# A change to a kernel

A Trainium2 kernel in raw Bass. Each change is traced through the code before it is run; then its result is given, and at the end why.

## The inputs

From the reference program:

~~~python
D_MODEL = 1024
BATCH = 1
SEQ = 256
DEPTH = 2
N_HEADS_MLA = 8
MLA_QK_NOPE = 64
MLA_QK_ROPE = 32
MLA_V = 64
MLA_Q_RANK = 768
MLA_KV_RANK = 256
MLA_QK = MLA_QK_NOPE + MLA_QK_ROPE
N_HEADS_SB = 8
SB_HEAD = 64
N_HEADS_MOBA = 8
MOBA_HEAD = 64
MOBA_BLOCK = 256
MOBA_TOPK = 3
MOBA_Q_CHUNK = 32
Q_BLOCK = 128
ROPE_THETA = 500000.0
PARTIAL_ROPE_DIM = MOBA_HEAD // 4
D_FF = 4 * D_MODEL
N_BRANCH = 3
EPS = 1e-6
NEG_INF = -1e30
W_MLA = N_HEADS_MLA * MLA_V
W_SB = N_HEADS_SB * SB_HEAD
W_MOBA = N_HEADS_MOBA * MOBA_HEAD
IN_SPLITS = (MLA_Q_RANK, MLA_KV_RANK, MLA_QK_ROPE, 3 * W_SB, 3 * W_MOBA, N_BRANCH * D_MODEL)
D_IN = sum(IN_SPLITS)
SPLIT_POINTS = [int(v) for v in np.cumsum(IN_SPLITS)[:-1]]
GRID_W = 64
CTX_LEN = 256
D_MIX = D_MODEL
W_F = D_MIX // 4
W_ATT = D_MIX // 4
W_CONV = D_MIX // 4
W_POOL = D_MIX // 4
HEAD_DIM = 64
N_HEADS = W_ATT // HEAD_DIM
N_KV_HEADS = N_HEADS // 2
GQA = N_HEADS // N_KV_HEADS
KV_DIM = N_KV_HEADS * HEAD_DIM
F_HEADS = 4
def setup_inputs(seed=0):
    out = dict(first_inputs(seed))
    for name, value in second_inputs(seed + 1).items():
        if name != "x":
            out[name + "_2"] = value
    return out
def setup_inputs(seed=0):
    import zlib
    import numpy as np
    out = dict(_drawn_inputs(seed))
    spreads = {}
    factors = {'norm1_g': 4.847,
     'q_norm_g': 8.0,
     'kv_norm_g': 8.0,
     'final_norm_g': 2.745,
     'ctx_2': 6.793,
     'b_mod_2': 2.819,
     'q_gain_2': 28.794,
     'k_gain_2': 29.594,
     'conv_b_2': 43.37,
     'pool_scale_2': 4.818}
    for name, (base, spread) in spreads.items():
        noise = np.random.default_rng([zlib.crc32(name.encode()), seed]).standard_normal(out[name].shape)
        drawn = base * np.exp(spread * noise) if base else spread * noise
        out[name] = __import__('jax').numpy.asarray(drawn.astype(out[name].dtype))
    for name, factor in factors.items():
        out[name] = (out[name] * factor).astype(out[name].dtype)
    return out
~~~

## The kernel

This version passes the check below. Parts that the changes do not touch are left out, as marked.

~~~python
# ... lines 1 to 5 stand in the diff
F32 = mybir.dt.float32
F32R = mybir.dt.float32r
BF16 = mybir.dt.bfloat16
I32 = mybir.dt.int32
ACT = mybir.ActivationFunctionType
ALU = mybir.AluOpType
AX_X = mybir.AxisListType.X
LN_EXP = "natural_log_exp_and_others"
P = 128
D = 1024
KT = D // P
S = 256
TT = S // P
DEPTH = 2
HD = 64
HALF = 16
EPS = 1e-6
NEG = -1e30
THETA = 500000.0
CW = 256
# ... lines 26 to 36 left out
HEAD_SCALE = 1.0 / 8.0
SBQ, SBK, SBV, QL, CKV, KPE = 0, 2, 4, 6, 9, 10
MBQ, MBK, MBV, UQ, UQ_PE, UKV = 11, 13, 15, 17, 19, 20
GB, WSB, GC, WMB, GA, WMLA, WOUT, FF = 21, 25, 27, 31, 33, 37, 39, 43
FF_ORDER = [("up", 0), ("up", 1), ("down", 0), ("up", 2), ("down", 1), ("up", 3), ("down", 2), ("down", 3)]
FF_STEPS = [(kind, q, c) for kind, q in FF_ORDER for c in range(4)]
N_CHUNKS = FF + len(FF_STEPS)
# ... lines 44 to 98 left out
RING = [sum(units_of(i % N_CHUNKS) for i in range(g)) for g in range(DEPTH * N_CHUNKS + 1)]
DONE = [sum(max(1, units_of(i % N_CHUNKS)) for i in range(g)) for g in range(DEPTH * N_CHUNKS + 1)]
UP_NO = {FF + i: 4 * q + c for i, (kind, q, c) in enumerate(FF_STEPS) if kind == "up"}
DOWN_END = {q: FF + i + 1 for i, (kind, q, c) in enumerate(FF_STEPS) if kind == "down" and c == 3}
NORM1, NORM_Q, NORM_KV, NORM2 = range(4)
K_IDENT, K_ONES, K_COL = 0, P, 2 * P
COL_EPS, COL_INV_MLA, COL_SGN_MLA, COL_INV_MB, COL_SGN_MB, COL_TINY = range(6)
# ... lines 106 to 145 left out
class Links:
    def __init__(self, engine, sem):
        self.engine, self.sem, self.n = engine, sem, 0
    def __call__(self, instruction):
        self.n += 1
        instruction.then_inc(self.sem, 1)
        self.engine.wait_ge(self.sem, self.n)
# ... lines 153 to 163 left out
        self.sem, self.left = sem, left
def reach(engine, counted, n):
    engine.wait_ge(counted.sem, counted.left + n)
class Memory:
    def __init__(self, nc, stack, tag):
        self.nc, self.stack, self.tag, self.sems = nc, stack, tag, []
    def sb(self, name, shape, dt=F32):
        return self.stack.enter_context(self.nc.sbuf_tensor(f"{self.tag}_{name}", shape, dt))
    def bank(self, name):
        return self.stack.enter_context(self.nc.psum_tensor(f"{self.tag}_{name}", [P, 512], F32))
    def sem(self, name):
        s = self.stack.enter_context(self.nc.semaphore(f"{self.tag}_{name}"))
        self.sems.append(s)
        return s
def layers(nc, a, keep, out):
    with ExitStack() as stack:
# ... lines 180 to 193 left out
        sq = m.sb("sq", [P, KT, S])
# ... lines 195 to 222 left out
        turned_rows, var = small[:, 14 * S:16 * S], small[:, 16 * S:17 * S]
        rstd = small[:, 17 * S + 8:18 * S + 8]
# ... lines 225 to 241 left out
        dense = [m.bank(f"dense{i}") for i in range(2)]
        misc = m.bank("misc")
        s_bank = [m.bank(f"s{i}") for i in range(2)]
        t_bank = [m.bank(f"t{i}") for i in range(2)]
# ... lines 246 to 250 left out
        acc = [s_bank[0], s_bank[1], t_bank[0], o_bank]
        rows_ps = misc
        ssq = {n: (t_bank[1] if n in (NORM1, NORM2) else misc)[:, 0:S] for n in (NORM1, NORM_Q, NORM_KV, NORM2)}
# ... lines 254 to 257 left out
        evacuated = [m.sem(f"evacuated{i}") for i in range(2)]
# ... lines 259 to 261 left out
            m.sem(n) for n in ("pos_ready", "pos_spread", "ang_ready", "sin_ready", "table_ready"))
# ... lines 263 to 268 stand in the diff
        ident, ones = k[:, K_IDENT:K_IDENT + P], k[:, K_ONES:K_ONES + P]
        tri, past = k[:, K_TRI:K_TRI + P], k[:, K_PAST:K_PAST + P]
        eps_col = k[:, K_COL + COL_EPS:K_COL + COL_EPS + 1]
# ... lines 272 to 275 left out
        place, before, came = {}, {}, [[] for _ in raw]
# ... lines 277 to 331 left out
        def view(t, j):
            nk, nc_ = shape_of(j)
            return t[:, 0:nk * nc_].rearrange("p (k c) -> p k c", k=nk)
        def half_columns(g, half):
            nk, nc_ = shape_of(g % N_CHUNKS) if g < DEPTH * N_CHUNKS else (KT, CW)
# ... lines 337 to 358 left out
        def wait_evacuated(engine, u):
            engine.wait_ge(evacuated[u % 2], u // 2 + 1)
# ... lines 361 to 404 left out
        def fold(dve, unit):
# ... lines 406 to 410 left out
            else:
                older = FOLDED[FOLDED.index(unit) - 1]
                dve.wait_ge(unit_folded, FOLDED.index(unit))
# ... lines 414 to 423 stand in the diff
        full2 = area_a.rearrange("p (k t) -> p k t", k=KT)
# ... lines 425 to 439 left out
        x_rstd = area[:, 19 * S:20 * S]
# ... lines 441 to 449 left out
        ctx_rstd = rstd2[:, 0, S:2 * S]
# ... lines 451 to 460 left out
        ctx_ssq, both_ssq, x_ssq = dense[0][:, 0:S], misc[:, 0:S], t_bank[1][:, 0:S]
        blk = k[:, K_BLK:K_BLK + P]
        tiny_col = k[:, K_COL + COL_TINY:K_COL + COL_TINY + 1]
# ... lines 464 to 467 left out
        ctx_turned, ctx_copied, ctx_squared, ctx_summed, ctx_guess, ctx_used, ctx_full_ready, ctx_hi_made, ctx_low_made = (
            m.sem(n) for n in ("ctx_turned", "ctx_copied", "ctx_squared", "ctx_summed", "ctx_guess", "ctx_used",
                               "ctx_full_ready", "ctx_hi_made", "ctx_low_made"))
        x2_ready, x_squared, both_summed, both_guess, both_used, x_summed, x_guess, x_used, x_scaled = (
# ... lines 472 to 532 left out
        def turn_tensor_behind(pe, step):
            pairs = {29: (0,), 30: (1,), 31: (2, 3)}.get(step, ())
            for i in pairs:
# ... lines 536 to 538 left out
                for t in (2 * i, 2 * i + 1):
                    last = pe.matmul(both_ssq, gains[:, t, :], x_sq[:, t, :], start=t == 0, stop=t == KT - 1)
            if step == 31:
                last.then_inc(both_summed, 1)
# ... lines 543 to 549 stand in the diff
                    act.activation(xc[:, 2 * i:2 * i + 2, :], turn_tiles[i], ACT.Copy).then_inc(ctx_copied, 1)
            if step == CTX_TURN + 1:
                act.wait_ge(ctx_copied, 4)
                for t in range(0, KT, 2):
# ... lines 554 to 560 stand in the diff
                act.wait_ge(x2_ready, i + 1)
                act.activation(x_sq[:, 2 * i:2 * i + 2, :], keep.x[:, 2 * i:2 * i + 2, :], ACT.Square).then_inc(x_squared, 1)
            if step == CTX_LOW:
                for t in range(KT):
                    act.wait_ge(ctx_full_ready, t + 1)
                    act.activation(h2_hi[:, t, S:2 * S], full2[:, t, S:2 * S], ACT.Identity,
                                   bias=keep.mod2[:, 0, t, 1:2]).then_inc(ctx_hi_made, 1)
        def turn_vector(dve, link, step, low_free):
            if step == 0:
                dve.wait_ge(cols2_ready, 1)
                link(dve.tensor_tensor(gain_sq[:], final_g, final_g, ALU.mult))
                dve.tensor_scalar(gain_sq[:], gain_sq[:], EPS, None, ALU.add).then_inc(gain_ready, 1)
            if step == CTX_TURN:
# ... lines 574 to 579 left out
                for s in range(2):
                    last = dve.scalar_tensor_tensor(out=amp2[:, s, :], in0=keep.mod2[:, 0, 8:16, s], scalar=1.0,
                                                    in1=cols2[:, 0, R2_NORM:R2_NORM + KT], op0=ALU.add, op1=ALU.mult)
# ... lines 583 to 590 stand in the diff
                    dve.scalar_tensor_tensor(out=full2[:, t, S:2 * S], in0=xc[:, t, :], scalar=amp2[:, 1, t:t + 1],
                                             in1=ctx_rstd, op0=ALU.mult, op1=ALU.mult).then_inc(ctx_full_ready, 1)
            if step == CTX_LOW:
                low_free()
                for t in range(KT):
                    dve.wait_ge(ctx_full_ready, t + 1)
                    dve.wait_ge(ctx_hi_made, t + 1)
                    dve.scalar_tensor_tensor(out=h2_lo[:, t, S:2 * S], in0=full2[:, t, S:2 * S],
                                             scalar=keep.mod2[:, 0, t, 1:2], in1=h2_hi[:, t, S:2 * S].bitcast(F32),
                                             op0=ALU.add, op1=ALU.subtract).then_inc(ctx_low_made, 1)
        def ctx_free(pe, n):
            pe.wait_ge(ctx_used, 1)
# ... lines 603 to 607 left out
        def second(l, before):
            ctx_out = l < DEPTH - 1
            T = 2 * S if ctx_out else S
# ... lines 611 to 628 left out
            squared, ssq2_done, rstd2_guess, ssq2_used, x_full, x_hi, x_low, c_hi, c_low = (
                Counted(second_sems[n], SECOND_COUNTS[n] * l) for n in ("squared", "ssq2_done", "rstd2_guess", "ssq2_used", "x_full", "x_hi", "x_low",
                                           "c_hi", "c_low"))
# ... lines 632 to 745 left out
            def tensor(pe):
# ... lines 747 to 751 left out
                def products(n, outs, first=None):
                    c = chunk_no[n]
                    for t in range(KT):
                        if t % 4 == 0:
                            wait_low2(pe, l, c, t // 4)
                        if first:
                            reach(pe, *first(t))
                        for i, (out, still, moving) in enumerate(outs):
                            pe.matmul(out, still[0](t), moving[0](t), start=t == i == 0, stop=False,
                                      skip_group_check=True)
                            pe.matmul(out, still[0](t), moving[1](t), start=False, stop=False, skip_group_check=True)
                            last = pe.matmul(out, still[1](t), moving[0](t), start=False, stop=t == KT - 1,
                                             skip_group_check=True)
                        if t == 3 and n == last_unit[c]:
                            last.then_inc(half2_used, 1)
                    return last
# ... lines 768 to 952 left out
                    next_squares((2, 3), range(SEQ2))
# ... lines 954 to 960 stand in the diff
                            act.wait_ge(half2_used, l * N_CHUNKS2 + c2 + 1)
                        else:
                            reach(act, unit2_done, last_unit[c2] + 1)
# ... lines 964 to 970 stand in the diff
                    for i in range(2):
                        reach(act, max2_ready, 2 * n + i + 1)
                        act.activation(prob2[i][:, 0:w], s_bank[i][:, 0:w], ACT.Exp, bias=nmax2[:, i:i + 1],
                                       accum_out=psums2[:, i:i + 1]).then_inc(exp2_ready.sem, 1)
                def after_by_keys(n):
                    w = 2 * S - jobs[n][0] * S
                    for i in range(2):
                        reach(act, second2_done, 2 * n + i + 1)
                        act.activation(prob2_t[i][:, 0:w], t_bank[i][:, 0:w], ACT.Copy).then_inc(prob2_t_ready.sem, 1)
# ... lines 980 to 988 left out
                def evacuate(n):
# ... lines 990 to 997 left out
                    elif name == "k":
                        act.activation(qk[:, 2, :], bank[:], ACT.Copy)
                        act.activation(qk_sq[:, 2, :], bank[:], ACT.Square).then_inc(done.sem, 1)
                    elif name == "v":
                        act.activation(v_features, bank[:], ACT.Copy).then_inc(done.sem, 1)
                    elif name in silu:
# ... lines 1004 to 1006 left out
                        act.activation(z, z, ACT.Ln, bias=one_col).then_inc(silu_soft.sem, 1)
# ... lines 1008 to 1010 left out
                    elif name == "fourier_head":
# ... lines 1012 to 1014 left out
                    else:
                        dst = {"uf": uf, "cb": cb, "cc": cc, "pool_mean": dt, "fourier_seq": yf}[name]
# ... lines 1017 to 1028 stand in the diff
                        reach(act, x_full, t + 1)
                        act.activation(h2_hi[:, t, 0:S], full2[:, t, 0:S], ACT.Identity, bias=mod[:, t, 0:1]).then_inc(
                            x_hi.sem, 1)
                def ctx_high():
                    for t in range(KT):
                        if t < KT // 2:
                            reach(act, x_full, KT + t + 1)
                            act.activation(h2_hi[:, t, S:2 * S], full2[:, t, S:2 * S], ACT.Identity,
                                           bias=mod[:, t, 1:2]).then_inc(c_hi.sem, 1)
                        else:
                            reach(act, context_ready, t - KT // 2 + 1)
                            act.activation(h2_hi[:, t, S:2 * S], full2[:, t, S:2 * S], ACT.Copy).then_inc(c_hi.sem, 1)
                if l == 0:
# ... lines 1042 to 1048 stand in the diff
                    x_high()
                    ctx_high()
                for n in range(len(todo)):
                    for i, stage in job_stages(n):
                        if stage == 2:
# ... lines 1054 to 1097 left out
            def gpsimd(pool):
# ... lines 1099 to 1103 left out
                if l:
                    reach(pool, x_full, KT + 1)
                    for t in range(KT // 2, KT, 2):
# ... lines 1107 to 1109 left out
                        for i in (t, t + 1):
                            pool.tensor_scalar(full2[:, i, S:2 * S], full2[:, i, S:2 * S], amp2[:, 1, i:i + 1],
                                               mod[:, i, 1:2], ALU.mult, ALU.add).then_inc(context_ready.sem, 1)
                for n in range(len(todo)):
# ... lines 1114 to 1123 left out
                    for half in range(2):
                        if new and low_by_pool(new[0], half):
# ... lines 1126 to 1135 stand in the diff
                    for t in range(KT):
                        dve.scalar_tensor_tensor(out=full2[:, t, 0:S], in0=keep.x[:, t, :], scalar=amp2[:, 0, t:t + 1],
                                                 in1=x_rstd, op0=ALU.mult, op1=ALU.mult).then_inc(x_full.sem, 1)
# ... lines 1139 to 1145 left out
                def ctx_lows():
                    for t in range(KT):
                        reach(dve, c_hi, t + 1)
                        out, whole, hi = h2_lo[:, t, S:2 * S], full2[:, t, S:2 * S], h2_hi[:, t, S:2 * S].bitcast(F32)
# ... lines 1150 to 1157 left out
                def head_norm(i):
                    r_, q = rstd_of(i), group_view(qk, i)
# ... lines 1160 to 1259 left out
                def scale_x(t):
                    dve.scalar_tensor_tensor(out=keep.x[:, t, :], in0=keep.x[:, t, :], scalar=final_g[:, t:t + 1],
# ... lines 1262 to 1285 stand in the diff
                    x_lows()
                    ctx_lows()
                for n in range(len(todo)):
                    for i, stage in job_stages(n):
                        if stage == 0:
# ... lines 1291 to 1316 left out
        def layer(l, next_x_ready, following=None):
            base = l * N_CHUNKS
            cols, mod = all_cols[:, l, :], all_mod[:, l, :]
            sq_ready, sq_added, ssq_done, rstd_guess, ssq_used, full_ready, h_hi_made, h_ready = (
                Counted(first_sems[n], FIRST_COUNTS[n] * l) for n in ("sq_ready", "sq_added", "ssq_done", "rstd_guess", "ssq_used", "full_ready", "h_hi_made", "h_ready"))
# ... lines 1322 to 1334 left out
            def tensor(pe):
                def products(j, outs, nk, first=None, frees=True, start=True, stop=True):
                    for t in range(nk):
                        if 2 * t in (0, nk):
                            pe.wait_ge(lo_made, 2 * (base + j) + 1 + (t > 0))
                        if first is not None:
                            reach(pe, *first(t))
                        for n, (out, still, moving) in enumerate(outs):
                            pe.matmul(out, still[0](t), moving[0](t), start=start and t == n == 0, stop=False,
                                      skip_group_check=True)
                            pe.matmul(out, still[0](t), moving[1](t), start=False, stop=False,
                                      skip_group_check=True)
                            last = pe.matmul(out, still[1](t), moving[0](t), start=False,
                                             stop=stop and t == nk - 1, skip_group_check=True)
                        if frees and 2 * t + 2 == nk:
                            last.then_inc(half_used, 1)
                    return last
# ... lines 1352 to 1375 left out
                def sum_squares(norm):
# ... lines 1377 to 1382 stand in the diff
                def latent_squares(norm):
                    lo, hi = (0, 2) if norm == NORM_Q else (6, 7)
                    reach(pe, sq_added, norm_added(norm))
                    reach(pe, ssq_used, norm)
                    pe.wait_ge(group_kept, groups_before(base + LAT_STEP[norm - NORM_Q]))
# ... lines 1388 to 1390 left out
                def scores(n):
                    branch, pair = n // 4, n % 4
                    q, kk, _ = qkv(branch)
                    if pair == 0:
                        for j in {SB: range(QL), MB: range(MBV, UQ), MLA: ()}[branch]:
                            wait_evacuated(pe, RING[base + j])
                        if branch == MB:
                            reach(pe, rope_done, rope_no[MBV - 1] + 1)
                        if branch == MLA:
                            for e in range(4):
                                wait_evacuated(pe, RING[base + UKV] + e)
# ... lines 1402 to 1417 left out
                    sums = [[(s_bank[i], q[r, pair, :], kk[r, pair, :]) for i, r in enumerate(halves_)]]
# ... lines 1419 to 1461 left out
                def bank_of(u):
                    if u >= 2:
                        wait_evacuated(pe, u - 2)
                    return dense[u % 2]
                def cut(parts_, c):
                    return [lambda t, part=part: part[:, t, c] for part in parts_]
                def two(bank):
                    return bank[:].rearrange("p (m t) -> p m t", m=2)
                def by_features(j, out, w, x, nk, width=P, **options):
                    outs = [(out[:, c, :], cut(w, slice(c * width, (c + 1) * width)), cut(x, slice(0, S)))
                            for c in range(2)]
                    return products(j, outs, nk, **options)
                def lead(j, chunks):
                    at = {i: two(bank_of(RING[base + i])) for i in chunks}
                    w = {i: [view(part[(base + i) % SPLIT], i) for part in (w_hi, w_lo)] for i in chunks}
                    for i in chunks:
                        for t in range(KT):
                            if 2 * t in (0, KT):
                                pe.wait_ge(lo_made, 2 * (base + i) + 1 + (t > 0))
# ... lines 1481 to 1496 left out
                def chunk(j):
# ... lines 1498 to 1505 left out
                    if j in (SBV, SBV + 1, MBV, MBV + 1):
                        out = two(bank_of(u))
                        outs = [(out[:, tt, :], cut(h, slice(tt * P, (tt + 1) * P)), cut(w, slice(0, CW)))
                                for tt in range(TT)]
                        products(j, outs, KT).then_inc(unit_done, 1)
                    elif j == KPE:
                        outs = [(bank_of(u)[:, 0:S], cut(w, slice(0, P)), cut(h, slice(0, S)))]
# ... lines 1513 to 1516 left out
                    elif j == UKV:
                        reach(pe, lat_ready, 8)
                        kv = (lat_hi[:, 6:8, :], lat_lo[:, 6:8, :])
                        for e in range(2):
                            by_features(j, two(bank_of(u + e)), [part[:, :, CW * e:CW * e + CW] for part in w], kv, 2,
                                        frees=False).then_inc(unit_done, 1)
# ... lines 1523 to 1547 left out
                for j in range(N_CHUNKS):
# ... lines 1549 to 1559 left out
                    if l == 0 and j == COLS2_STEP:
                        pe.wait_ge(cols2_in, 16 * (8 * DEPTH + 1))
                        pe.transpose(t_bank[0][:, 0:n_rows2], rows2, k[0:n_rows2, K_IDENT:K_IDENT + n_rows2]).then_inc(
                            cols2_turned, 1)
                    if l == DEPTH - 1:
                        turn_tensor_before(pe, j - FF, dense_free)
# ... lines 1566 to 1577 stand in the diff
                        reach(act, full_ready, 8 * n + t + 1)
                        shift = mod[:, 24 * n + t:24 * n + t + 1]
                        act.activation(h_hi[:, t, :], full[:, t, :], ACT.Identity, bias=shift).then_inc(
                            h_hi_made.sem, 1)
                def latent_high(norm):
                    lo, hi = (0, 6) if norm == NORM_Q else (6, 8)
                    reach(act, lat_scaled, norm - NORM_Q + 1)
                    for t in range(lo, hi):
                        act.activation(lat_hi[:, t, :], lat[:, t, :], ACT.Copy,
                                       scale=cols[:, R_QN + t:R_QN + t + 1]).then_inc(lat_hi_made.sem, 1)
# ... lines 1588 to 1615 left out
                def evacuate(j):
                    if is_out(j) or WOUT <= j < FF or is_down(j):
                        return
                    for e in range(units_of(j)):
# ... lines 1620 to 1623 left out
                        if j < SBV:
                            dst = (sb_q if j < SBK else sb_k)[:, 2 * (j % 2):2 * (j % 2) + 2, :]
                            act.activation(dst, two, ACT.Copy,
                                           scale=HEAD_SCALE if j < SBK else 1.0).then_inc(done, 1)
# ... lines 1628 to 1636 left out
                        elif j < MBV:
                            act.activation(ropes[j][0], two, ACT.Copy,
                                           scale=HEAD_SCALE if j < MBK else 1.0).then_inc(done, 1)
# ... lines 1640 to 1646 left out
                        elif j < WOUT:
                            t = 2 * ((j - GB) % 6)
                            if t == 0 and j > GB:
                                wait_evacuated(act, RING[base + j] - 1)
                            g = gate[:, t:t + 2, :]
                            act.activation(g, two, ACT.Exp, scale=-1.0).then_inc(done, 1)
                            wait_evacuated(act, u)
                            link(act.activation(g, g, ACT.Ln, bias=one_col))
                            act.activation(g, g, ACT.Exp, scale=-1.0).then_inc(gate_ready.sem, 1)
                        else:
# ... lines 1657 to 1661 left out
                            act.activation(relu_sq[n % 2], relu[n % 2], ACT.Square)
                            if c == 0 and q >= 2:
                                act.wait_ge(unit_done, DONE[base + DOWN_END[q - 2]])
# ... lines 1665 to 1672 stand in the diff
                    for half in range(2):
                        split_high(act, 1, half)
# ... lines 1675 to 1681 stand in the diff
                        reach(act, following["x_ready"], j - FF - 28)
                        square_pair(j - FF - 29).then_inc(sq_ready.sem, 1)
                    if j == FF:
                        rstd_start(NORM2, D)
                        h_high(1)
                    for n, stage in pair_stage(j):
# ... lines 1688 to 1701 left out
                                merged_hi.sem, 1)
                    if l == 0 and j == COLS2_STEP:
# ... lines 1704 to 1710 stand in the diff
                    nonlocal added
                    if added:
                        reach(pool, sq_added, added)
                    added += 1
                    pool.tensor_tensor(sq[:, to, :], sq[:, to, :], sq[:, source, :], ALU.add).then_inc(sq_added.sem, 1)
# ... lines 1716 to 1719 left out
                for j in range(N_CHUNKS):
                    if j in (QL + 1, QL + 2):
                        wait_evacuated(pool, RING[base + j - 1])
                        wait_evacuated(pool, RING[base + j])
                        add_squares(slice(0, 2), slice(2 * (j - QL), 2 * (j - QL) + 2))
                    if j == CKV:
                        wait_evacuated(pool, RING[base + j])
                        add_squares(slice(6, 7), slice(7, 8))
                    if j in (WOUT + 2, WOUT + 3):
                        reach(pool, sq_ready, 4 + j - WOUT)
                        add_squares(slice(0, 2), slice(2 * (j - WOUT - 1), 2 * (j - WOUT - 1) + 2))
                    if WMB <= j < GA:
                        for e in range(2):
                            t = 4 * (j - WMB) + 2 * e
                            wait_evacuated(pool, RING[base + j] + e)
                            pool.tensor_tensor(merged[:, t:t + 2, :], merged[:, t:t + 2, :], gated[:, t:t + 2, :],
# ... lines 1736 to 1743 stand in the diff
                    if l or n:
                        rstd_end(norm, D)
                    dve.wait_ge(group_kept, GROUPS.index((l, "ada", 2 * n)) + 1)
                    link(dve.scalar_tensor_tensor(out=amp[:, n, :], in0=mod[:, 24 * n + 8:24 * n + 16], scalar=1.0,
                                                  in1=cols[:, (R_N1, R_N2)[n]:(R_N1, R_N2)[n] + KT], op0=ALU.add,
                                                  op1=ALU.mult))
                    for t in range(KT):
                        dve.scalar_tensor_tensor(out=full[:, t, :], in0=keep.x[:, t, :], scalar=amp[:, n, t:t + 1],
                                                 in1=rstd[:], op0=ALU.mult, op1=ALU.mult).then_inc(full_ready.sem, 1)
# ... lines 1753 to 1821 left out
                def evacuate_out(j, e):
# ... lines 1823 to 1825 left out
                    dve.wait_ge(unit_done, DONE[base + j] + e + 1)
# ... lines 1827 to 1829 left out
                    dve.tensor_tensor(dst[:, t:t + 2, :], gate[:, t:t + 2, :],
                                      dense[u % 2][:].rearrange("p (m t) -> p m t", m=2),
                                      ALU.mult).then_inc(evacuated[u % 2], 1)
                    if first == 2:
                        wait_evacuated(dve, u)
                        dve.tensor_tensor(merged[:, t:t + 2, :], merged[:, t:t + 2, :], gated[:, t:t + 2, :],
                                          ALU.add).then_inc(merge_added.sem, 1)
                def evacuate(j):
                    if j in ropes:
                        rope(j)
# ... lines 1840 to 1846 stand in the diff
                        dve.tensor_tensor(ff_lo[q % 2][:, 2 * c:2 * c + 2, :], relu_sq[n % 2],
                                          ff_hi[q % 2][:, 2 * c:2 * c + 2, :].bitcast(F32),
                                          ALU.subtract).then_inc(ff_ready.sem, 1)
# ... lines 1850 to 1863 stand in the diff
                norm_x(0, NORM1)
# ... lines 1865 to 1867 left out
                for j in range(N_CHUNKS):
                    if j == FF:
# ... lines 1870 to 1897 left out
            return tensor, scalar, gpsimd, vector, dict(sq_ready=sq_ready, ssq_done=ssq_done, rstd_guess=rstd_guess,
                                                        ssq_used=ssq_used, x_ready=x_ready)
# ... lines 1900 to 1907 left out
        sq_ready, ssq_done, rstd_guess, ssq_used, x_ready = (
# ... lines 1909 to 1911 left out
        with nc.Block() as block:
# ... lines 1913 to 2000 left out
            def _(pe):
# ... lines 2002 to 2036 left out
                for stage in second_stages:
                    stage[1](pe)
# ... lines 2039 to 2044 stand in the diff
                act.activation(c_exp, c_ps, ACT.Exp, scale=-1.0).then_inc(c_expd, 1)
                for i in range(4):
                    act.wait_ge(x_turned, i + 1)
                    act.activation(keep.x[:, 2 * i:2 * i + 2, :], x_banks[i][:].rearrange("p (k t) -> p k t", k=2),
                                   ACT.Copy).then_inc(x_ready.sem, 1)
                    act.activation(sq[:, 2 * i:2 * i + 2, :], x_banks[i][:].rearrange("p (k t) -> p k t", k=2),
                                   ACT.Square).then_inc(sq_ready.sem, 1)
                act.wait_ge(ang_ready, 1)
                act.activation(turn, ang, ACT.Sin).then_inc(sin_ready, 1)
                act.activation(half_ang, ang, ACT.Sin, scale=0.5).then_inc(sin_ready, 1)
                act.preload_act_table_set(LN_EXP)
                act.wait_ge(cols_turned, 1)
# ... lines 2057 to 2070 stand in the diff
                dve.wait_ge(pos_in, 16)
                dve.tensor_copy(pos_f, pos_i).then_inc(pos_ready, 1)
                dve.wait_ge(c_expd, 1)
                link(dve.tensor_scalar(c_exp, c_exp, 1.0, None, ALU.add))
# ... lines 2075 to 2084 left out
                for part in (PI_HI, PI_MID, PI_LO):
                    link(dve.scalar_tensor_tensor(out=ang, in0=turn, scalar=-part, in1=ang, op0=ALU.mult, op1=ALU.add))
# ... lines 2087 to 2089 left out
                dve.tensor_scalar(cos_mla[:], half_ang[:, 0, :], -2.0, 1.0, ALU.mult, ALU.add)
                dve.tensor_scalar(cos_mb[:], half_ang[:, 1, :], -2.0, 1.0, ALU.mult, ALU.add)
# ... lines 2092 to 2099 stand in the diff
                keep_group(dve, link, 0)
                dve.wait_ge(late_in, 16)
                for _, _, _, vector, _ in stages:
                    vector(dve, link)
                for stage in second_stages:
                    stage[4](dve, link)
# ... lines 2106 to 2161 left out
def program(nc, a, out):
    with ExitStack() as stack:
        keep = Keep(Memory(nc, stack, "keep"))
# ... lines 2165 to 2192 left out
~~~

## The check

Each version is built for the chip and then run in the instruction-level simulator with its race detector on. The run must end, and the outputs must be finite and agree with the reference within bounds. A version can fail by a data race, a semaphore race, a deadlock, NaN or inf, wrong values, a read of memory that it has not written, or a refusal by the build. The simulator fills memory that was never written with NaN and refuses most reads of bytes that still belong to an earlier tile.

## Change 1, to the kernel above

~~~diff
--- before.py
+++ after.py
@@ -1,5 +1,6 @@
 from contextlib import ExitStack
 from functools import partial
+from itertools import count
 import numpy as np
 import concourse.bass as bass
 from concourse import mybir
@@ -263,6 +264,8 @@
         neg_ready = m.sem("neg_ready")
         hi_made, lo_made, half_used, unit_done = (m.sem(n) for n in ("hi_made", "lo_made", "half_used", "unit_done"))
         unit_folded, unit_summed, group_kept = (m.sem(n) for n in ("unit_folded", "unit_summed", "group_kept"))
+        tile_ready, tile_squared = m.sem("tile_ready"), m.sem("tile_squared")
+        log_taken, roots = m.sem("log_taken"), count(1)
         act_link, dve_link = m.sem("act_link"), m.sem("dve_link")
         values_done = [m.sem(f"values_done{l}") for l in range(DEPTH)]
         k = keep.consts
@@ -414,10 +417,13 @@
                 done = dve.scalar_tensor_tensor(out=w[:], in0=w[:], scalar=factor, in1=raw[place[older][0]][:],
                                                 op0=ALU.mult, op1=ALU.add)
             done.then_inc(unit_folded, 1)
-        def newton(dve, link, sums, r_, dim, eps, used):
-            dve.tensor_scalar(var[:], sums, 1.0 / dim, eps, ALU.mult, ALU.add).then_inc(used[0], 1)
+        def newton(dve, link, sums, r_, dim, eps, guess, used):
+            dve.wait_ge(log_taken, next(roots))
+            link(dve.tensor_scalar(var[:], sums, 1.0 / dim, eps, ALU.mult, ALU.add))
+            dve.wait_ge(*guess)
+            dve.scalar_tensor_tensor(out=var[:], in0=var[:], scalar=-0.5, in1=r_, op0=ALU.mult, op1=ALU.mult).then_inc(
+                used[0], 1)
             dve.wait_ge(*used)
-            link(dve.scalar_tensor_tensor(out=var[:], in0=var[:], scalar=-0.5, in1=r_, op0=ALU.mult, op1=ALU.mult))
             link(dve.tensor_tensor(var[:], var[:], r_, ALU.mult))
             link(dve.scalar_tensor_tensor(out=r_, in0=var[:], scalar=1.5, in1=r_, op0=ALU.add, op1=ALU.mult))
         area_a, area_b = units, mb
@@ -543,7 +549,7 @@
                 for t in range(KT):
                     last = pe.matmul(x_ssq, ones, x_sq[:, t, :], start=t == 0, stop=t == KT - 1)
                 last.then_inc(x_summed, 1)
-        def turn_scalar(act, link, step):
+        def turn_scalar(act, link, logged, step):
             if step == CTX_TURN:
                 for i in range(4):
                     act.wait_ge(ctx_turned, i + 1)
@@ -554,7 +560,7 @@
                     act.activation(ctx_sq[:, t:t + 2, :], xc[:, t:t + 2, :], ACT.Square).then_inc(ctx_squared, 1)
             if step == CTX_NORM:
                 act.wait_ge(ctx_summed, 1)
-                link(act.activation(ctx_rstd, ctx_ssq, ACT.Ln, bias=eps_col, scale=1.0 / D))
+                logged(act.activation(ctx_rstd, ctx_ssq, ACT.Ln, bias=eps_col, scale=1.0 / D))
                 act.activation(ctx_rstd, ctx_rstd, ACT.Exp, scale=-0.5).then_inc(ctx_guess, 1)
             if step >= CTX_NORM + 1:
                 i = step - CTX_NORM - 1
@@ -583,8 +589,7 @@
                 link(last)
                 dve.tensor_tensor(amp2[:, 0, :], amp2[:, 0, :], final_g, ALU.mult).then_inc(amp2_ready, 1)
             if step == CTX_NORM:
-                dve.wait_ge(ctx_guess, 1)
-                newton(dve, link, ctx_ssq, ctx_rstd, D, EPS, (ctx_used, 1))
+                newton(dve, link, ctx_ssq, ctx_rstd, D, EPS, (ctx_guess, 1), (ctx_used, 1))
             if step == CTX_NORM + 1:
                 dve.wait_ge(amp2_ready, 1)
                 for t in range(KT):
@@ -954,7 +959,7 @@
                 else:
                     wait_evacuated2(pe, unit_no["out", 3])
                     turn_out(1)
-            def scalar(act, link):
+            def scalar(act, link, logged):
                 def buffer_free(c2):
                     def wait(half):
                         if half == 0:
@@ -964,7 +969,7 @@
                     return wait
                 def rstd_start(norm, dim, r_, ssq_):
                     reach(act, ssq2_done, norm)
-                    link(act.activation(r_, ssq_, ACT.Ln, bias=eps_col, scale=1.0 / dim))
+                    logged(act.activation(r_, ssq_, ACT.Ln, bias=eps_col, scale=1.0 / dim))
                     act.activation(r_, r_, ACT.Exp, scale=-0.5).then_inc(rstd2_guess.sem, 1)
                 def after_scores(n):
                     w = 2 * S - jobs[n][0] * S
@@ -1017,12 +1022,12 @@
                         act.activation(dst[:, halves(e), 0:T], by_half(bank), ACT.Copy).then_inc(done.sem, 1)
                 def norm_first():
                     act.wait_ge(both_summed, 1)
-                    link(act.activation(x_rstd, both_ssq, ACT.Ln, bias=tiny_col, scale=1.0 / D))
+                    logged(act.activation(x_rstd, both_ssq, ACT.Ln, bias=tiny_col, scale=1.0 / D))
                     act.activation(x_rstd, x_rstd, ACT.Exp, scale=-0.5).then_inc(both_guess, 1)
                 def norm_between():
                     for s, r_ in enumerate((x_rstd, ctx_rstd)):
                         act.wait_ge(before["summed"], s + 1)
-                        link(act.activation(r_, (misc, t_bank[1])[s][:, 0:S], ACT.Ln, bias=eps_col, scale=1.0 / D))
+                        logged(act.activation(r_, (misc, t_bank[1])[s][:, 0:S], ACT.Ln, bias=eps_col, scale=1.0 / D))
                         act.activation(r_, r_, ACT.Exp, scale=-0.5).then_inc(squared.sem, 1)
                 def x_high():
                     for t in range(KT):
@@ -1042,7 +1047,7 @@
                     norm_first()
                     x_high()
                     act.wait_ge(x_summed, 1)
-                    link(act.activation(rstd[:], x_ssq, ACT.Ln, bias=eps_col, scale=1.0 / D))
+                    logged(act.activation(rstd[:], x_ssq, ACT.Ln, bias=eps_col, scale=1.0 / D))
                     act.activation(rstd[:], rstd[:], ACT.Exp, scale=-0.5).then_inc(x_guess, 1)
                 else:
                     norm_between()
@@ -1126,10 +1131,12 @@
                             split_low2(pool, *new, half)
             def vector(dve, link):
                 def newton2(norm, dim, r_, v_, ssq_):
+                    dve.wait_ge(log_taken, next(roots))
+                    link(dve.tensor_scalar(v_, ssq_, 1.0 / dim, EPS, ALU.mult, ALU.add))
                     reach(dve, rstd2_guess, norm)
-                    dve.tensor_scalar(v_, ssq_, 1.0 / dim, EPS, ALU.mult, ALU.add).then_inc(ssq2_used.sem, 1)
+                    dve.scalar_tensor_tensor(out=v_, in0=v_, scalar=-0.5, in1=r_, op0=ALU.mult, op1=ALU.mult).then_inc(
+                        ssq2_used.sem, 1)
                     reach(dve, ssq2_used, norm + (2 if l else 0))
-                    link(dve.scalar_tensor_tensor(out=v_, in0=v_, scalar=-0.5, in1=r_, op0=ALU.mult, op1=ALU.mult))
                     link(dve.tensor_tensor(v_, v_, r_, ALU.mult))
                     link(dve.scalar_tensor_tensor(out=r_, in0=v_, scalar=1.5, in1=r_, op0=ALU.add, op1=ALU.mult))
                 def x_tiles():
@@ -1262,24 +1269,21 @@
                                              in1=rstd[:], op0=ALU.mult, op1=ALU.mult).then_inc(x_scaled, 1)
                 scale_at = [n for n, (name, _) in enumerate(todo) if name == "uf"] if l == 0 else []
                 if l == 0:
-                    dve.wait_ge(both_guess, 1)
-                    newton(dve, link, both_ssq, x_rstd, D, EPS * EPS, (both_used, 1))
+                    newton(dve, link, both_ssq, x_rstd, D, EPS * EPS, (both_guess, 1), (both_used, 1))
                     dve.wait_ge(amp2_ready, 1)
                     x_tiles()
                     x_lows()
-                    dve.wait_ge(x_guess, 1)
-                    newton(dve, link, x_ssq, rstd[:], D, EPS, (x_used, 1))
+                    newton(dve, link, x_ssq, rstd[:], D, EPS, (x_guess, 1), (x_used, 1))
                     scale_x(0)
                 else:
                     for s in range(2):
                         last = dve.scalar_tensor_tensor(out=amp2[:, s, :], in0=mod[:, 8:16, s], scalar=1.0,
                                                         in1=cols[:, R2_NORM:R2_NORM + KT], op0=ALU.add, op1=ALU.mult)
                     link(last)
-                    reach(dve, squared, 1)
-                    newton(dve, link, misc[:, 0:S], x_rstd, D, EPS, (ssq2_used.sem, ssq2_used.left + 1))
+                    newton(dve, link, misc[:, 0:S], x_rstd, D, EPS, (squared.sem, squared.left + 1),
+                           (ssq2_used.sem, ssq2_used.left + 1))
                     x_tiles()
-                    reach(dve, squared, 2)
-                    newton(dve, link, t_bank[1][:, 0:S], ctx_rstd, D, EPS, (ssq2_used.sem, ssq2_used.left + 2))
+                    newton(dve, link, t_bank[1][:, 0:S], ctx_rstd, D, EPS, (squared.sem, squared.left + 2), (ssq2_used.sem, ssq2_used.left + 2))
                     for t in range(KT // 2):
                         dve.scalar_tensor_tensor(out=full2[:, t, S:2 * S], in0=xc[:, t, :], scalar=amp2[:, 1, t:t + 1],
                                                  in1=ctx_rstd, op0=ALU.mult, op1=ALU.mult).then_inc(x_full.sem, 1)
@@ -1377,6 +1381,8 @@
                     reach(pe, sq_added, norm_added(norm))
                     for t in (0, 1, 6, 7):
                         if t == 6:
+                            pe.wait_ge(tile_squared, 2 * l + (norm == NORM2))
+                        if t == 7:
                             reach(pe, sq_ready, 4 * (norm == NORM2) + 4)
                         last = pe.matmul(ssq[norm], ones, sq[:, t, :], start=t == 0, stop=t == 7)
                     last.then_inc(ssq_done.sem, 1)
@@ -1566,12 +1572,14 @@
                     chunk(j)
                     if l == DEPTH - 1:
                         turn_tensor_behind(pe, j - FF)
-            def scalar(act, link):
+            def scalar(act, link, logged):
                 def square_pair(i):
                     return act.activation(sq[:, 2 * i:2 * i + 2, :], keep.x[:, 2 * i:2 * i + 2, :], ACT.Square)
+                def square_tile(t):
+                    return act.activation(sq[:, t, :], keep.x[:, t, :], ACT.Square)
                 def rstd_start(norm, dim):
                     reach(act, ssq_done, norm + 1)
-                    link(act.activation(rstd[:], ssq[norm], ACT.Ln, bias=eps_col, scale=1.0 / dim))
+                    logged(act.activation(rstd[:], ssq[norm], ACT.Ln, bias=eps_col, scale=1.0 / dim))
                     act.activation(rstd[:], rstd[:], ACT.Exp, scale=-0.5).then_inc(rstd_guess.sem, 1)
                 def h_high(n):
                     for t in range(KT):
@@ -1665,8 +1673,10 @@
                             act.activation(ff_hi[q % 2][:, 2 * c:2 * c + 2, :], relu[n % 2],
                                            ACT.Square).then_inc(ff_hi_made.sem, 1)
                 if l:
+                    act.wait_ge(tile_ready, 2 * l)
+                    square_tile(6).then_inc(tile_squared, 1)
                     reach(act, x_ready, 4)
-                    square_pair(3).then_inc(sq_ready.sem, 1)
+                    square_tile(7).then_inc(sq_ready.sem, 1)
                     rstd_start(NORM1, D)
                 h_high(0)
                 if l == 0:
@@ -1675,7 +1685,12 @@
                     act.wait_ge(late_in, 16)
                     act.activation(keep.neg_bf[:], k[:, K_NEG:K_NEG + P], ACT.Copy).then_inc(neg_ready, 1)
                 for j in range(N_CHUNKS):
-                    if WOUT < j <= FF:
+                    if j == FF:
+                        act.wait_ge(tile_ready, 2 * l + 1)
+                        square_tile(6).then_inc(tile_squared, 1)
+                        wait_evacuated(act, RING[base + j - 1])
+                        square_tile(7).then_inc(sq_ready.sem, 1)
+                    elif WOUT < j < FF:
                         wait_evacuated(act, RING[base + j - 1])
                         square_pair(j - WOUT - 1).then_inc(sq_ready.sem, 1)
                     if following and j > FF + 28:
@@ -1704,7 +1719,7 @@
                         act.wait_ge(cols2_turned, 1)
                         act.activation(keep.cols2[:], t_bank[0][:, 0:n_rows2], ACT.Copy).then_inc(cols2_ready, 1)
                     if l == DEPTH - 1:
-                        turn_scalar(act, link, j - FF)
+                        turn_scalar(act, link, logged, j - FF)
             def gpsimd(pool):
                 added = 0
                 def add_squares(to, source):
@@ -1736,8 +1751,7 @@
                                                ALU.add).then_inc(merge_added.sem, 1)
             def vector(dve, link):
                 def rstd_end(norm, dim):
-                    reach(dve, rstd_guess, norm + 1)
-                    newton(dve, link, ssq[norm], rstd[:], dim, EPS, (ssq_used.sem, ssq_used.left + norm + 1))
+                    newton(dve, link, ssq[norm], rstd[:], dim, EPS, (rstd_guess.sem, rstd_guess.left + norm + 1), (ssq_used.sem, ssq_used.left + norm + 1))
                 def spread(t, n):
                     return t[:].rearrange("p (a t) -> p a t", a=1).broadcast_to([P, n, S])
                 def norm_x(n, norm):
@@ -1840,7 +1854,7 @@
                     elif WOUT <= j < FF:
                         u = RING[base + j]
                         dve.wait_ge(unit_done, DONE[base + j] + 1)
-                        residual(2 * (j - WOUT), dense[u % 2], 16).then_inc(evacuated[u % 2], 1)
+                        residual(2 * (j - WOUT), dense[u % 2], 16, j == FF - 1).then_inc(evacuated[u % 2], 1)
                     elif j in UP_NO:
                         n, (_, q, c) = UP_NO[j], FF_STEPS[j - FF]
                         reach(dve, ff_hi_made, n + 1)
@@ -1850,14 +1864,16 @@
                     elif is_down(j) and FF_STEPS[j - FF][1] == 3:
                         c = FF_STEPS[j - FF][2]
                         dve.wait_ge(unit_done, DONE[base + j + 1])
-                        last = residual(2 * c, acc[c], 40)
+                        last = residual(2 * c, acc[c], 40, c == 3 and l < DEPTH - 1)
                         last.then_inc(next_x_ready, 1)
-                def residual(t, bank, gate_at):
+                def residual(t, bank, gate_at, apart=False):
                     for c in range(2):
                         last = dve.scalar_tensor_tensor(
                             out=keep.x[:, t + c, :], in0=bank[:, c * S:(c + 1) * S],
                             scalar=mod[:, gate_at + t + c:gate_at + t + c + 1], in1=keep.x[:, t + c, :],
                             op0=ALU.mult, op1=ALU.add)
+                        if apart and c == 0:
+                            last.then_inc(tile_ready, 1)
                     return last
                 def low_free():
                     dve.wait_ge(unit_done, DONE[base + DOWN_END[2]])
@@ -2039,6 +2055,7 @@
             @block.scalar
             def _(act):
                 link = Links(act, act_link)
+                logged = Links(act, log_taken)
                 act.wait_ge(const_in, 16)
                 act.activation(keep.ident_bf[:], k[:, K_IDENT:K_IDENT + P], ACT.Copy).then_inc(neg_ready, 1)
                 act.wait_ge(c_turned, 1)
@@ -2057,14 +2074,14 @@
                 act.activation(all_cols[:], cols_ps.rearrange("p (l r) -> p l r", l=DEPTH), ACT.Copy).then_inc(
                     cols_ready, 1)
                 reach(act, ssq_done, 1)
-                link(act.activation(rstd[:], ssq[NORM1], ACT.Ln, bias=eps_col, scale=1.0 / D))
+                logged(act.activation(rstd[:], ssq[NORM1], ACT.Ln, bias=eps_col, scale=1.0 / D))
                 act.activation(rstd[:], rstd[:], ACT.Exp, scale=-0.5).then_inc(rstd_guess.sem, 1)
                 for half in range(2):
                     split_high(act, 0, half)
                 for _, scalar, _, _, _ in stages:
-                    scalar(act, link)
+                    scalar(act, link, logged)
                 for stage in second_stages:
-                    stage[2](act, link)
+                    stage[2](act, link, logged)
             @block.vector
             def _(dve):
                 link = Links(dve, dve_link)
@@ -2092,8 +2109,7 @@
                 dve.tensor_scalar(sin_mla[:], turn[:, 0, :], const_col(COL_SGN_MLA), None, ALU.mult)
                 dve.tensor_scalar(sin_mb[:], turn[:, 1, :], const_col(COL_SGN_MB), None, ALU.mult).then_inc(
                     table_ready, 1)
-                reach(dve, rstd_guess, 1)
-                newton(dve, link, ssq[NORM1], rstd[:], D, EPS, (ssq_used.sem, 1))
+                newton(dve, link, ssq[NORM1], rstd[:], D, EPS, (rstd_guess.sem, 1), (ssq_used.sem, 1))
                 for half in range(2):
                     split_low(dve, 0, half)
                 dve.wait_ge(cols_ready, 1)
~~~

### Trace

1. Inventory, in diff order.
- Imports `count`.
- Adds semaphores `tile_ready`, `tile_squared`, `log_taken` and the Python counter `roots`, starting at 1.
- `newton`: gains a `guess` argument; waits on `log_taken`; its `used` increment moves to the second instruction. Touches `var`, `sums`, `r_`.
- `turn_scalar`, both `scalar` functions, `norm_first`, `norm_between`, the x root and the first root in the block: Ln goes through `logged` instead of `link`.
- `newton2`: same shape as `newton`, on `v_`, `ssq_`, `ssq2_used`.
- Newton callers: the guess wait becomes an argument.
- `sum_squares`: tile 6 waits on `tile_squared`, tile 7 on `sq_ready`.
- ACT: `square_tile(6)` and `square_tile(7)` replace `square_pair(3)` at the start of layer 1 and at `j == FF`.
- `residual`: `apart` raises `tile_ready` after its first tile (t = 6).
- Scalar block: builds `logged` and passes it to every stage.

2. `logged`. `Links(act, log_taken)` makes the n-th Ln raise `log_taken` to n and then makes ACT itself wait for n. The following in-place Exp on `r_` thus still waits for its Ln. `act_link` keeps its own count, incremented only by the remaining `link` calls, so removing some calls leaves no gap. Only ACT increments `log_taken`.

3. Does `next(roots)` on DVE number the roots as ACT does? ACT starts with the block's NORM1 (1), and DVE's first newton call is also that NORM1 (1). In layer 0 both go through the latent roots and NORM2. Layer 1 has NORM1, the latents and NORM2, then `CTX_NORM` inside the FF steps. `second(0)` on ACT is `norm_first`, then the `x_ssq` root; DVE has `both_ssq`, then `x_ssq`; head roots follow. `second(1)` is misc, then `t_bank[1]`, on both sides, and its head roots. The latent and head call sites are left out. Their printed guess waits (`norm + 1`, `norm`) already count up one ACT counter each, `rstd_guess` and `rstd2_guess`. The generator advances only when DVE code is built, so numbering is by DVE program order, as required.

4. Can the new wait deadlock? For `second(0)`, ACT runs Ln, Exp, then `x_high`, which waits for `x_full`; DVE's first newton needs only that Ln and Exp, then `x_tiles` supplies `x_full`. ACT reaches the second Ln afterwards. `log_taken` is raised before the guess, so each new wait asks for less than the wait that follows it. No cycle arises.

5. The early `tensor_scalar` reads `sums` in PSUM. The Ln waited for the PE sum (`ssq_done`, `ctx_summed`, `both_summed`, `x_summed`, `before["summed"]`), and DVE waits for that Ln's completion. So PE's write and ACT's read of the bank are both finished. ACT's concurrent Exp reads and writes `r_`, in SBUF. Two engines in one PSUM bank and quadrant would collide, by the Trainium skill's page on PSUM. Here `norm_between`'s second Ln may overlap DVE's read, but it reads `t_bank[1]` while DVE reads `misc`: separate banks.

6. Is the bank released too soon? `used[0]` rides on the `scalar_tensor_tensor`, issued after `link(...)` waited for the PSUM-reading instruction. Release is later than before, never earlier. `dve.wait_ge(*used)` then orders the write of `var` before the next multiply. The total of `used` is still one per newton.

7. Could `var` or `v_` be overwritten while still read? The last newton instruction reading `var` is linked, so DVE has waited for it. The write moves ahead only of the Exp's completion; Exp touches `r_` alone, and `var` is columns `16 * S:17 * S` while `rstd` begins at `17 * S + 8`. The allocation of `v_` is left out. The value is unchanged: (var·-0.5·r)·r, plus 1.5, times r.

8. `r_` is first read on DVE in the `scalar_tensor_tensor`, after `dve.wait_ge(*guess)`. Each caller passes what the removed line waited for: `ctx_guess` 1, `both_guess` 1, `x_guess` 1, `squared.left + 1` and `+ 2`, `rstd_guess.left + norm + 1`. For the block's NORM1, left is 0, giving 1. `both_ssq` keeps `EPS * EPS`. Operands are legal: one PSUM tensor with immediates, then SBUF tensors.

9. `tile_ready` by hand. Layer 0, `j == FF - 1`: residual with t = 6 raises 1 after tile 6. Layer 0's last down step (c == 3) raises 2. Layer 1, `FF - 1`: 3; its last down step has `apart` false. ACT waits `2 * l + 1` = 1 and 3 at FF, and `2 * l` = 2 at the start of layer 1. All match. In `residual`, c == 1 rebinds `last`, so the returned instruction gets `evacuated` or `next_x_ready` and none gets two increments.

10. Tile 7. ACT keeps `wait_evacuated(act, RING[base + j - 1])` and `reach(act, x_ready, 4)` before `square_tile(7)`. Pairs 0 to 2 still give three `sq_ready` increments, and tile 7 the fourth: 4, and 8 after NORM2. While ACT squares tile 6, DVE writes tile 7: disjoint columns.

11. Does `square_tile(6)` overwrite `sq` tile 6 while PE or Pool reads it? At FF the earlier users include the latent squares (6 += 7 on Pool, then PE); ACT's KV `rstd_start` waits `ssq_done`, which follows both; the later users through `gated`, which is `sq`, come before `tile_ready` by way of `merge_added`. At layer 1's start the earlier reader is NORM2's sum, and ACT waited for it too. Pool's NORM2 adds cover tiles 0 to 5 only.

12. PE. `tile_squared` becomes 1 (layer 0, FF), 2 (layer 1, NORM1), 3 (layer 1, FF); PE waits 1, 2, 3. For layer 0 NORM1 the formula gives 0, so tile 6 would be read before its `sq_ready`. Is that call made? ACT and DVE run layer 0's NORM1 in the block (`reach(act, ssq_done, 1)`, `if l or n: rstd_end`), and the layer's ACT code guards with `if l:`. PE's corresponding lines are left out, so no such call is shown and the possibility stays as residual risk.

13. DVE's later read of `keep.x` in `norm_x` follows `log_taken`, hence PE's sum, hence both tile squares and the residual writes. Three extra semaphores are a small growth; their total is not printed.

14. Weighing: no printed line shows a fault. The riskiest access is the early PSUM read by DVE, closed by `dve.wait_ge(log_taken, next(roots))` with matching order; next is tile 6 on PE, closed by `pe.wait_ge(tile_squared, 2 * l + (norm == NORM2))` for every call that the printed code implies. A pass is expected; the remaining doubt is a data race should layer 0's NORM1 use `sum_squares`.

Verdict before the run: it passes the check (chance of passing: 86 in 100).

### Result

The version passed the check.

## Why change 1 passed

A near version failed with a data race:

~~~text
PsumBankConflict: PSUM bank conflict (core 0): DVE READ(first_dense1) and the earlier PE WRITE(first_dense1) both use PSUM bank 1, partitions 0-31, and nothing orders them: the earlier instruction is PE instruction #2336 and engine DVE is only synchronized with PE instructions through #2324.
Prior Instruction I-3342 :  PE Matmult out=[dt.float32@first_dense1_set+256:[[512, 128], [1, 256]]] in=[dt.float32r@first_h_parts_set+1792:[[4096, 128], [1, 256]], dt.float32r@first_w_lo0_set+1920:[[2048, 128], [1, 128]]] start_tensor_calc=False stop_tensor_calc=True tile_size=(128, 128) tile_position=(0, 0)  update:S[first_unit_done]++1
[cut]
~~~

From that version to this one (the hunks that bear on the fault; 4 others are left out):

~~~diff
--- before.py
+++ after.py
@@ -265,5 +265,5 @@
         hi_made, lo_made, half_used, unit_done = (m.sem(n) for n in ("hi_made", "lo_made", "half_used", "unit_done"))
         unit_folded, unit_summed, group_kept = (m.sem(n) for n in ("unit_folded", "unit_summed", "group_kept"))
-        tile_done = m.sem("tile_done")
+        tile_ready, tile_squared = m.sem("tile_ready"), m.sem("tile_squared")
         log_taken, roots = m.sem("log_taken"), count(1)
         act_link, dve_link = m.sem("act_link"), m.sem("dve_link")
@@ -1475,8 +1477,4 @@
                     outs = [(out[:, c, :], cut(w, slice(c * width, (c + 1) * width)), cut(x, slice(0, S)))
                             for c in range(2)]
-                    if j in (FF - 1, N_CHUNKS - 1):
-                        start, frees = options.pop("start", True), options.pop("frees", True)
-                        products(j, outs[:1], nk, start=start, frees=False, **options).then_inc(tile_done, 1)
-                        return products(j, outs[1:], nk, start=False, frees=frees, **options)
                     return products(j, outs, nk, **options)
                 def lead(j, chunks):
@@ -1847,7 +1854,6 @@
                     elif WOUT <= j < FF:
                         u = RING[base + j]
-                        whole = (unit_done, DONE[base + j] + 1)
-                        residual(2 * (j - WOUT), dense[u % 2], 16,
-                                 ((tile_done, 2 * l + 1) if j == FF - 1 else whole, whole)).then_inc(evacuated[u % 2], 1)
+                        dve.wait_ge(unit_done, DONE[base + j] + 1)
+                        residual(2 * (j - WOUT), dense[u % 2], 16, j == FF - 1).then_inc(evacuated[u % 2], 1)
                     elif j in UP_NO:
                         n, (_, q, c) = UP_NO[j], FF_STEPS[j - FF]
@@ -1858,15 +1864,15 @@
                     elif is_down(j) and FF_STEPS[j - FF][1] == 3:
                         c = FF_STEPS[j - FF][2]
-                        whole = (unit_done, DONE[base + j + 1])
-                        last = residual(2 * c, acc[c], 40, ((tile_done, 2 * l + 2) if j == N_CHUNKS - 1 else whole, whole))
+                        dve.wait_ge(unit_done, DONE[base + j + 1])
+                        last = residual(2 * c, acc[c], 40, c == 3 and l < DEPTH - 1)
                         last.then_inc(next_x_ready, 1)
-                def residual(t, bank, gate_at, by_tile=None):
+                def residual(t, bank, gate_at, apart=False):
                     for c in range(2):
-                        if by_tile:
-                            dve.wait_ge(*by_tile[c])
                         last = dve.scalar_tensor_tensor(
                             out=keep.x[:, t + c, :], in0=bank[:, c * S:(c + 1) * S],
                             scalar=mod[:, gate_at + t + c:gate_at + t + c + 1], in1=keep.x[:, t + c, :],
                             op0=ALU.mult, op1=ALU.add)
+                        if apart and c == 0:
+                            last.then_inc(tile_ready, 1)
                     return last
                 def low_free():
~~~

It holds because the tile split starts only after PE has left the bank. In `evacuate`, `dve.wait_ge(unit_done, DONE[base + j] + 1)` precedes `residual(...)`. `residual` then reads `bank[:, c * S:(c + 1) * S]` twice and raises `tile_ready` after c = 0. Only ACT's squares of `keep.x`, which is SBUF, are handed over early.

The near version handed over on PE instead. `by_features` ran `outs[:1]`, raised `tile_done`, then ran `outs[1:]` into the same bank; the first read in DVE's `residual` waited only for `tile_done`. The message's write is `first_dense1_set+256`, the second half's last matmul, with `first_unit_done`. That points to `j == FF - 1`, since the down steps use `acc`. The distance 2336 − 2324 = 12 matches t = 4 to 7 at three matmuls each, so #2324 is likely the one raising `half_used`.

The deciding rule is on the skill's PSUM page: two engines may not access one bank and quadrant together, even at disjoint columns. The message applies it to bank 1, partitions 0-31.

The early root read is safe by `dve.wait_ge(log_taken, next(roots))`: the logarithm waited for PE's sum and has finished.

The trace in hindsight. The forecast was right. Step 5 decided the early root read, and step 9 the `tile_ready` counts, recounted as 1, 2, 3 against the waits 1, 2, 3. Step 9 never tested which DVE wait on PE precedes `residual`'s PSUM read, the place where the near version broke. Steps 3, 7, 11, 12 and 13 rested partly on left-out lines: the order of the latent and head roots, the place of `v_`, the latent reads of `sq`, layer 0's NORM1 and the semaphore total. The pass settles the doubts of 3, 7, 11, 12 and 13 for this check only; no run on a chip is shown.

To carry over. When a consumer is released tile by tile from a matmul result, check whether the tiles share a PSUM bank: disjoint columns do not separate PE's writes from VectorE's reads, so the split belongs after the wait for the whole bank.
